# A change to a kernel

A Trainium2 kernel in raw Bass. Each change is traced through the code before it is run; then its result is given, and at the end why.

## The inputs

From the reference program:

~~~python
D_MODEL = 1024
BATCH = 1
SEQ = 1024
DEPTH = 2
N_EVEN = (DEPTH + 1) // 2
N_ODD = DEPTH // 2
MLA_HEADS = 8
MLA_NOPE = 64
MLA_ROPE = 32
MLA_V = 64
MLA_Q_RANK = 256
MLA_KV_RANK = 128
MLA_COLS = MLA_Q_RANK + MLA_KV_RANK + MLA_ROPE
MLA_SCALE = (MLA_NOPE + MLA_ROPE) ** -0.5
Q_BLOCK = 128
GDN_HEADS = 8
GDN_DK = 64
GDN_DV = 64
GDN_CONV = 4
GDN_CHUNK = 64
GDN_QKV = GDN_HEADS * (2 * GDN_DK + GDN_DV)
GDN_COLS = GDN_QKV + 2 * GDN_HEADS + GDN_HEADS * GDN_DV
HY_IN = MLA_COLS + GDN_COLS
HY_MIX = MLA_HEADS * MLA_V + GDN_HEADS * GDN_DV
RET_HEADS = 8
RET_DK = D_MODEL // RET_HEADS
RET_DV = 2 * D_MODEL // RET_HEADS
RET_CHUNK = 128
RET_IN = RET_HEADS * (2 * RET_DK + 2 * RET_DV)
RET_MIX = RET_HEADS * RET_DV
N_GROUPS = 4
EXPERTS_PER_GROUP = 8
N_EXPERTS = N_GROUPS * EXPERTS_PER_GROUP
TOP_K_IN_GROUP = 2
EXPERT_FF = 512
MOE_BLOCK = 128
ROPE_BASE = 10000.0
LN_EPS = 1e-5
RMS_EPS = 1e-6
DEEPNORM_ALPHA = (2.0 * DEPTH) ** 0.25
N_MOD = 6
~~~

The reference program's inputs, by name, type and shape:

~~~text
x: float32 [1, 1024, 1024]
c: float32 [1, 1024]
positions: int32 [1, 1024]
ada_w: float32 [2, 1024, 6144]
ada_b: float32 [2, 6144]
ln_mix_g: float32 [2, 1024]
ln_mix_b: float32 [2, 1024]
ln_ffn_g: float32 [2, 1024]
ln_ffn_b: float32 [2, 1024]
hy_w_in: float32 [1, 1024, 2480]
mla_q_norm: float32 [1, 256]
mla_w_uq: float32 [1, 256, 768]
mla_kv_norm: float32 [1, 128]
mla_w_ukv: float32 [1, 128, 1024]
gdn_conv_w: float32 [1, 4, 1536]
gdn_a_log: float32 [1, 8]
gdn_dt_bias: float32 [1, 8]
gdn_norm: float32 [1, 64]
hy_w_out: float32 [1, 1024, 1024]
ret_w_in: float32 [1, 1024, 6144]
ret_gn_g: float32 [1, 2048]
ret_gn_b: float32 [1, 2048]
ret_w_out: float32 [1, 2048, 1024]
moe_w_group: float32 [2, 1024, 4]
moe_b_group: float32 [2, 4]
moe_w_expert: float32 [2, 1024, 32]
moe_b_expert: float32 [2, 32]
moe_w_gate: float32 [2, 32, 1024, 512]
moe_w_up: float32 [2, 32, 1024, 512]
moe_w_down: float32 [2, 32, 512, 1024]
~~~

## The kernel

This version passes the check below. Parts that the changes do not touch are left out, as marked.

~~~python
import math
from contextlib import ExitStack
import numpy as np
import concourse.bass as bass
from concourse import mybir
from concourse.alu_op_type import AluOpType as ALU
P = 128
D = 1024
T = 1024
NT = T // P
KD = D // P
DEPTH = 2
NMOD = 6
# ... lines 14 to 17 left out
HEADS = 8
# ... lines 19 to 27 left out
RDK, RDV = 128, 256
RET_MIX = HEADS * RDV
# ... lines 30 to 44 left out
FIRST = 2
# ... lines 46 to 52 left out
    def __init__(self, eng, sem, base=0):
        self.eng, self.sem, self.base, self.n = eng, sem, base, 0
# ... lines 55 to 60 left out
class Program:
    def __init__(self, nc, io):
        self.nc, self.io = nc, io
        self.keep = ExitStack()
        self.stages, self.left, self.cleared = 0, [], []
    def sb(self, ctx, name, shape, dt=F32):
        return ctx.enter_context(self.nc.sbuf_tensor(name, shape, dt))
    def ps(self, ctx, name, shape, dt=F32):
        return ctx.enter_context(self.nc.psum_tensor(name, shape, dt))
    def sems(self, ctx, tag, *names):
        while self.cleared and self.cleared[0][0] < self.stages:
            for h in self.cleared.pop(0)[1]:
                self.nc.release_semaphore(h)
        got = [self.nc.alloc_semaphore(f"{tag}_{n}") for n in names]
        ctx.callback(self.left.extend, got)
        return got
    def columns(self, t):
        return self.hT[:, :, t * P:(t + 1) * P]
    def keep_warm(self, pe, bank, n):
        for _ in range(n):
            pe.matmul(bank, self.ident[:, :], self.cos[:, :, :].rearrange("p t f -> p (t f)"), start=True, stop=True,
                      skip_group_check=True)
    def clear_left(self):
        nums = [h.num for h in self.left]
        if nums:
            self.nc.clear_and_free_semaphores(list(self.left))
            self.cleared.append((self.stages, [self.nc.alloc_semaphore(f"cleared_{n}", num=n) for n in nums]))
# ... lines 88 to 93 left out
        return ctx.enter_context(self.nc.Block(no_gpsimd_drain=True))
def ada_panel(io, v, kk):
    layer, m = v // NMOD, v % NMOD
    return io["ada_w"][layer, kk * P:(kk + 1) * P, m * D:(m + 1) * D]
def constants(g, x, hw):
    nc, io = g.nc, g.io
# ... lines 100 to 103 left out
    g.before = g.sb(k, "before", [P, P])
# ... lines 105 to 108 left out
    g.cols = g.sb(k, "cols", [P, P])
# ... lines 110 to 124 left out
        rows = g.sb(ctx, "rows", [P, P])
# ... lines 126 to 141 left out
        w_in = g.sems(ctx, "c", *[f"w_in{i}" for i in range(FIRST * KD)])
# ... lines 143 to 270 left out
    def __init__(self, g, ctx, tag, layer, which, norm=None):
        self.g, self.norm = g, norm
        self.pt = [g.ps(ctx, f"{tag}_pt{i}", [P, 512]) for i in range(2)]
        self.turned, self.act_out, self.dve_out = g.sems(ctx, tag, "turned", "act_out", "dve_out")
        self.shift, self.scale = g.mod[:, layer, 3 * which, :], g.mod[:, layer, 3 * which + 1, :]
        if norm:
            self.plain = self.shift, self.scale
            self.folded, = g.sems(ctx, tag, "folded")
            self.scale = g.sb(ctx, f"{tag}_scale", [P, KD])[:, :]
            self.shift = g.sb(ctx, f"{tag}_shift", [P, KD])[:, :]
# ... lines 281 to 288 left out
        for half, out in enumerate((self.act_out, self.dve_out)):
# ... lines 290 to 299 left out
        for kk in range(4):
# ... lines 301 to 305 left out
        for kk in range(4, 8):
# ... lines 307 to 309 left out
def modulate(g, tag, layer, which):
    nc = g.nc
    with ExitStack() as ctx:
        tiles = [Turn(g, ctx, f"{tag}{i}", layer, which) for i in range(2)]
# ... lines 314 to 324 left out
        def _(dve):
            for t in range(NT):
                tiles[t % 2].vector(dve, t // 2, g.columns(t))
def bc(ap, shape):
    return ap.to_broadcast(list(shape))
class GatedDelta:
# ... lines 331 to 336 stand in the diff
        self.egs = sb("egs", [P, NT, HEADS // 2])
        self.rows_dram = g.nc.dram_tensor("gd_rows", [NT * HEADS, P], F32).ap()
        self.inv_dram = [[g.nc.dram_tensor(f"gd_inv{k}{u}", [P, HEADS * 64], F32).ap() for u in range(2)] for k in range(2)]
        self.low_dram = [g.nc.dram_tensor(f"gd_low{u}", [64, 256], F32).ap() for u in range(2)]
class ConvolveWeights:
    def __init__(self, g, ctx):
        self.w = [ctx.enter_context(g.nc.sbuf_tensor(f"gc_w{u}", [P, KD, P], F32, side="right")) for u in range(2)]
        self.w_in = g.sems(ctx, "gc", "w_in0", "w_in1")
        self.cols = g.io["hy_w_in"][0].rearrange("(k p) n -> p k n", p=P)[:, :, MLA_COLS:MLA_COLS + QKV]
    def load(self, sp, m):
        sp.dma_start(self.w[m % 2][:, :, :], self.cols[:, :, m * P:(m + 1) * P]).then_inc(self.w_in[m % 2], 16)
def gdn_convolve(g, o, d, cw):
    nc, io = g.nc, g.io
    H = HEADS
    NQK = 2 * H * GD // P
    with ExitStack() as ctx:
        w, w_in = cw.w, cw.w_in
        acc = [g.sb(ctx, f"gc_acc{u}", [P, T]) for u in range(2)]
        sq = [g.sb(ctx, f"gc_sq{u}", [P, T]) for u in range(2)]
        rn = [g.sb(ctx, f"gc_rn{u}", [P, T]) for u in range(2)]
# ... lines 357 to 363 left out
        rows = g.sb(ctx, "gc_rows", [NT * H, P])
# ... lines 365 to 390 left out
            def panel(n):
                if n >= LAND:
                    sp.wait_ge(added, n - LAND + 1)
                sp.dma_start(land[n % LAND][:, :], ada_panel(io, NMOD + n // KD, n % KD)).then_inc(land_in[n % LAND], 16)
# ... lines 395 to 582 left out
    def __init__(self, g, ctx):
        self.NA = MLA_COLS + 2 * HEADS
        right = lambda name, n: ctx.enter_context(g.nc.sbuf_tensor("hi_" + name, [P, KD, n], F32, side="right"))
        self.wa, self.wg = right("wa", self.NA), right("wg", HEADS * GD)
        self.w_in, self.gate_w_in = g.sems(ctx, "hi", "w_in", "gate_w_in")
# ... lines 588 to 595 left out
    nc, io = g.nc, g.io
# ... lines 597 to 600 left out
        wa, wg, w_in, gate_w_in = hw.wa, hw.wg, hw.w_in, hw.gate_w_in
# ... lines 602 to 614 left out
        pa = [g.ps(ctx, f"hi_pa{i}", [P, 512]) for i in range(2)]
# ... lines 616 to 643 left out
        STEPS = (NMOD - FIRST) * KD
        PER = STEPS // NT
# ... lines 646 to 799 left out
def attention(g, o, cw):
    nc, io = g.nc, g.io
    NB = T // P
    PAIR = HEADS // 2
    ORDER = (0, 1, 2, 3, 4, 5, 6, 7)
    ITEMS = [(m, i, u) for m in range(PAIR) for i in (ORDER if m % 2 == 0 else ORDER[::-1]) for u in range(2)]
    NI = len(ITEMS)
    STEPS = NI // 2
    PIECES = 6
    halves = [ITEMS[n][1] // 4 + 1 for n in range(NI)]
    halves_before = [sum(halves[:n]) for n in range(NI + 1)]
    with ExitStack() as ctx:
        wk, w_in = o.wk, o.wk_in
# ... lines 813 to 825 left out
        (krok, prepd, kept, qfirst, scored, maxed, probs, turned, pTok, pv, invd, normed, mixd) = g.sems(
            ctx, "at", "krok", "prepd", "kept", "qfirst", "scored", "maxed", "probs", "turned", "pTok",
            "pv", "invd", "normed", "mixd")
# ... lines 829 to 946 left out
        def _(dve):
# ... lines 948 to 974 left out
            for s in range(STEPS):
# ... lines 976 to 982 left out
                for half in range(halves[b]):
                    turned_copy(b, half)
# ... lines 985 to 991 stand in the diff
    with ExitStack() as ctx:
        sb = lambda name, shape, dt=F32: g.sb(ctx, "dr_" + name, shape, dt)
        ring = lambda name, n, shape: [sb(f"{name}{i}", shape) for i in range(n)]
# ... lines 995 to 1006 left out
        vn = sb("vn", [P, H, GD])
        oss, ors = sb("oss", [P, H]), sb("ors", [P, H])
        y = ring("y", 2, [P, H, GD])
        state = sb("state", [P, H // 2, GD])
        bank = [g.ps(ctx, f"dr_b{i}", [P, 512]) for i in range(8)]
        names = ("masks units zeroed diffd decayd hexp turnk turnv kdecd vd ltm ltd atm atd solved turnedx lms "
                 "qgd kgd pmm pmd tw wt tsub ssub low12 s12d kgm xd qgm txm vnd om kvm std osq ossum ossd ori orsd yd yT "
                 "mixd step blank").split()
        S = dict(zip(names, g.sems(ctx, "dr", *names)))
# ... lines 1016 to 1029 left out
        def blocks(n, b, k):
            at = B * (k % 4)
            return d.inv_dram[n][b][B * k:B * k + B, :].rearrange("j (h c) -> h j c", c=64)[:, :, at:at + B]
        @block.sync
        def _(sp):
# ... lines 1035 to 1045 left out
            def low_parts(c):
# ... lines 1047 to 1050 left out
                for k in range(8):
                    at = B * k
# ... lines 1053 to 1081 left out
            for it in TURNS:
# ... lines 1083 to 1086 left out
                if valid(it + 3):
                    low_in(it + 3)
                if valid(it + 2):
                    inverse_in(it + 2)
                if valid(it + 5) and it + 5 >= 2:
# ... lines 1092 to 1097 stand in the diff
            ch = Chain(pool, S["masks"])
            ch.do(pool.memset(state[:, :, :], 0.0))
# ... lines 1100 to 1124 left out
            def joins(c):
                pool.wait_ge(S["blank"], 4)
                pool.wait_ge(S["ltd"], 2 * c + 2)
                for k in range(2):
# ... lines 1129 to 1131 left out
                    for at in range(0, P, 2 * n):
                        to = at % 64 + n
# ... lines 1134 to 1154 left out
        def _(pe):
# ... lines 1156 to 1216 left out
            def solved_values(r):
                wait("xd", 2 * r + 2)
                wait("s12d", r + 1)
                for h in range(H):
                    for i in range(2):
                        q = slice(64 * i, 64 * i + 64)
                        mm = pe.matmul(bank[7][q, h * GD:(h + 1) * GD], SF[r % 2][:, h, q], x[:, h, :], start=True, stop=True,
                                       skip_group_check=True)
                mm.then_inc(S["txm"], 1)
            def scores(b, src, done):
                if src:
                    wait("kdecd", b)
                    wait("vd", b)
# ... lines 1230 to 1235 left out
            def read_out(r):
                wait("vnd", r + 1)
                wait("atd", 2 * r + 2)
# ... lines 1239 to 1244 left out
            def added(r):
                wait("kdecd", r + 1)
                for h in range(H):
# ... lines 1248 to 1253 stand in the diff
                    wait("xd", 2 * r + 4)
                for m in range(4):
# ... lines 1256 to 1259 left out
            for it in TURNS:
# ... lines 1261 to 1265 left out
                if valid(r):
                    predicted(r)
# ... lines 1268 to 1274 stand in the diff
                if valid(l):
                    first_products(l, 1)
# ... lines 1277 to 1279 left out
                if valid(b):
                    scores(b, 0, "atm")
# ... lines 1282 to 1288 stand in the diff
                    last_first(l)
                if valid(b):
# ... lines 1291 to 1294 left out
        def _(act):
# ... lines 1296 to 1300 left out
            def values(b):
                wait("turnv", b + 1)
                if b >= 3:
                    wait("xd", 2 * (b - 2))
                act.copy(f8(v[b % 3]), bank[5][:, :]).then_inc(S["vd"], 1)
# ... lines 1306 to 1471 left out
class Hybrid:
    def __init__(self, g, ctx):
        self.mixT = g.sb(ctx, "mixT0", [P, KD, T])
        self.ab = g.sb(ctx, "gdn_ab", [P, NT, 2 * HEADS])
        self.gate = g.sb(ctx, "gdn_gate", [P, NT, HEADS * GD])
        self.ffn_rows = g.sb(ctx, "ffn1_rows", [2 * KD, P])
        self.ffn_dram = g.nc.dram_tensor("ffn1_rows_dram", [2, D], F32).ap()
        self.ffn_out, self.ffn_in = g.sems(ctx, "ffn1", "out", "in")
# ... lines 1480 to 1482 left out
    def attention_inputs(self, g, ctx):
        self.latT = g.sb(ctx, "latT", [P, 3, T])
        self.wk = g.sb(ctx, "at_wk", [P, HEADS, NOPE])
        self.wk_in, = g.sems(ctx, "at", "wk_in")
# ... lines 1487 to 1492 stand in the diff
        self.g, self.x_dram, self.out_dram = g, x_dram, out_dram
        self.gain_row, self.bias_row = gain, bias
        self.gate = g.mod[:, layer, gate, :]
        sb = lambda name, shape: g.sb(ctx, f"{tag}_{name}", shape)
        self.gate_b = sb("gate_b", [P, D])
        self.gain_b = sb("gain_b", [P, D])
        self.bias_b = sb("bias_b", [P, D])
        self.diag = sb("diag", [P, KD, P])
        if normed:
            self.x_gain, self.x_bias = sb("x_gain", [P, D]), sb("x_bias", [P, D])
        self.x = [sb(f"x{i}", [P, D]) for i in range(self.NX)]
        self.z = [sb(f"z{i}", [P, D]) for i in range(self.NZ)]
        self.stats = sb("stats", [P, 2, 2, 6])
        self.mv = sb("mv", [P, NT, 2])
        self.rstd = sb("rstd", [P, NT])
        self.nmr = sb("nmr", [P, NT])
        names = "rows x_rows x_gained x_done diagd gated gatec zmul zsum stat moments rooted rstdd nmrd normed gained done".split()
        self.S = dict(zip(names, g.sems(ctx, tag, *names)))
        self.x_in = g.sems(ctx, tag, *[f"x_in{i}" for i in range(self.NX)])
        self.stored = g.sems(ctx, tag, *[f"stored{i}" for i in range(self.NZ)])
    def load_rows(self, sp):
        sp.dma_start(self.gain_b[:, :], self.gain_row.partition_broadcast(P)).then_inc(self.S["rows"], 16)
        sp.dma_start(self.bias_b[:, :], self.bias_row.partition_broadcast(P)).then_inc(self.S["rows"], 16)
# ... lines 1516 to 1520 left out
    def store(self, sp, t):
        sp.wait_ge(self.S["done"], t + 1)
        sp.dma_start(self.out_dram[t * P:(t + 1) * P, :], self.z[t % self.NZ][:, :])\
            .then_inc(self.stored[t % self.NZ], 16)
    def first_rows(self, sp):
        if self.normed:
            for out, row in zip((self.x_gain, self.x_bias), self.normed):
                sp.dma_start(out[:, :], row.partition_broadcast(P)).then_inc(self.S["x_rows"], 16)
        self.load_x(sp, 0)
    def traffic(self, sp, router):
        for t in range(NT + 3):
            if 0 < t < NT:
                self.load_x(sp, t)
            if t == 1:
                self.load_rows(sp)
                router.loads(sp)
            if t >= 3:
                self.store(sp, t - 3)
        for i in range(self.NZ):
            sp.wait_ge(self.stored[i], 16 * len(range(i, NT, self.NZ)))
    def gate_diag(self, dve):
        for kk in range(KD):
            dve.tensor_scalar(self.diag[:, kk, :], self.g.ident[:, :], self.gate[:, kk:kk + 1], None, ALU.mult)\
                .then_inc(self.S["diagd"], 1)
    def gate_rows(self, pe, banks):
        pe.wait_ge(self.S["diagd"], KD)
        for half in range(2):
            mm = pe.matmul(banks[:, half * 512:(half + 1) * 512], self.g.ones[:, :],
                           self.diag[:, 4 * half:4 * half + 4, :], start=True, stop=True)
        mm.then_inc(self.S["gated"], 1)
    def gate_copy(self, act, banks):
        act.wait_ge(self.S["gated"], 1)
        act.copy(self.gate_b[:, :], banks[:, :]).then_inc(self.S["gatec"], 1)
# ... lines 1554 to 1567 left out
        S, z = self.S, self.z[t % self.NZ]
# ... lines 1569 to 1573 left out
        for n, cols in enumerate([slice(0, D)] if t < NT - 1 else [slice(0, 512), slice(512, D)]):
# ... lines 1575 to 1593 left out
        S, r = self.S, self.rstd[:, t:t + 1]
# ... lines 1595 to 1600 left out
        S, x = self.S, self.x[t % self.NX][:, :]
# ... lines 1602 to 1608 left out
        S, z = self.S, self.z[t % self.NZ]
# ... lines 1610 to 1616 left out
        S = self.S
# ... lines 1618 to 1629 left out
class Router:
    N = NG + NE
    def __init__(self, g, ctx, tag, layer):
        self.g, self.io, self.layer = g, g.io, layer
        right = lambda name, shape: ctx.enter_context(g.nc.sbuf_tensor(f"{tag}_{name}", shape, F32, side="right"))
        self.w, self.bias = right("w", [P, KD, self.N]), right("bias", [P, self.N])
        self.L = right("L", [P, NT, self.N])
        self.w_in, self.b_in, self.sums, self.copied_first, self.copied, self.back, self.done = g.sems(
            ctx, tag, "w_in", "b_in", "sums", "copied_first", "copied", "back", "done")
    def loads(self, sp):
        io, layer = self.io, self.layer
# ... lines 1641 to 1647 left out
    BATCHES = ((0, 2), (4, 1), (6, 1))
    COLUMNS = (0, 512, 256)
    def place(self, t):
        for n, (first, count) in enumerate(self.BATCHES):
# ... lines 1652 to 1654 left out
    def sum_batch(self, pe, n, bank, turn):
        first, count = self.BATCHES[n]
# ... lines 1657 to 1660 left out
        for kk in range(KD):
# ... lines 1662 to 1667 left out
    def copy_half(self, eng, copy, n, h, rows, bank):
        first, count = self.BATCHES[n]
        row, col = self.place(first + h * count)
        part, cols = slice(row, row + self.N), slice(col, col + count * P)
        eng.wait_ge(self.sums, n + 1)
        copy(rows[part, cols], bank[part, cols]).then_inc(self.copied if n else self.copied_first, 1)
    def turn_batch(self, pe, n, bank, rows):
        first, count = self.BATCHES[n]
# ... lines 1676 to 1685 left out
    def add_bias(self, dve, n, bank):
        first, count = self.BATCHES[n]
        if n == 0:
            dve.wait_ge(self.b_in, 32)
        dve.wait_ge(self.back, n + 1)
        halves = bank[:, :].rearrange("p (h c) -> p h c", h=2)[:, :, first * self.N:(first + count) * self.N]
# ... lines 1692 to 1736 stand in the diff
                if t >= 3:
                    pe.wait_ge(rn.S["zmul"], t - 2)
                if mix_dram is not None:
                    pe.wait_ge(tile_in[t], 16)
                products = [(kk, half) for kk in range(nk) for half in range(2)]
# ... lines 1742 to 1753 stand in the diff
            pe.wait_ge(rn.S["zmul"], NT - 2)
            router.sum_batch(pe, 0, early, rn.turn)
            rn.tensor(pe, NT - 1)
            pe.wait_ge(rn.S["zmul"], NT + 1)
# ... lines 1758 to 1763 left out
        def _(dve):
# ... lines 1765 to 1771 left out
            router.add_bias(dve, 1, back[1])
            router.add_bias(dve, 2, back[2])
        @block.scalar
# ... lines 1775 to 1781 stand in the diff
            rn.turn.scalar(act, NT - 1, g.columns(NT - 1))
# ... lines 1783 to 1793 stand in the diff
        at = off = 0
        for width in (RDK, RDK, RDV, RDV):
            cols = w_dram[:, :, at:at + HEADS * width].rearrange("p k (h n) -> p k h n", n=width)
            self.parts.append((off, width, cols))
            at += HEADS * width
            off += width
    def load(self, sp, h):
        for off, width, cols in self.parts:
            sp.dma_start(self.w[h % 2][:, :, off:off + width], cols[:, :, h, :]).then_inc(self.w_in[h % 2], 16)
# ... lines 1803 to 1808 stand in the diff
    PAIRED = STEPS // 2
    PER = NT // 2
    KH = KD // 2
    HK = RDK // 2
# ... lines 1813 to 1816 left out
    with ExitStack() as ctx:
        sb = lambda name, shape, dt=F32: g.sb(ctx, f"ret_{name}", shape, dt)
        w, w_in = rw.w, rw.w_in
# ... lines 1820 to 1833 left out
        proj = [sb(f"proj{i}", [P, W]) for i in range(4)]
        qkT = [sb(f"qkT{i}", [P, 2, P]) for i in range(2)]
        scores = [sb(f"scores{i}", [P, P]) for i in range(2)]
        state = [sb(f"state{i}", [P, RDV]) for i in range(2)]
        z = [sb(f"z{i}", [P, RDV]) for i in range(4)]
        zT = [sb(f"zT{i}", [P, RDV]) for i in range(4)]
        stats = [sb(f"stats{i}", [P, 6]) for i in range(2)]
        mv = [sb(f"mv{i}", [P, 2]) for i in range(2)]
        rstd = [sb(f"rstd{i}", [P, 1]) for i in range(2)]
        pa, pb, pc, pd = (g.ps(ctx, f"ret_p{n}", [P, 512]) for n in "abcd")
        p_turn = g.ps(ctx, "ret_pturn", [P, 512])
        p_scores = g.ps(ctx, "ret_pscores", [P, 512])
        p_out = g.ps(ctx, "ret_pout", [P, 512])
        p_back = g.ps(ctx, "ret_pback", [P, 512])
        names = ("rows placed rates exps hsums wsums0 wsums one six two_half seven five one_two four_c three_d two_sum three_sum c22 c21 c12 "
                 "taken gated roped turned turnc scored masked out moments logs roots norms gained back backc").split()
        S = dict(zip(names, g.sems(ctx, "ret", *names)))
        stored = g.sems(ctx, "ret", *[f"stored{i}" for i in range(4)])
        block = g.stage(ctx)
        before = lambda s: max(s, 0)
        after = lambda s: s + 1
# ... lines 1855 to 1857 left out
        def first(p, upper):
            return g.hT[:, 0:KH, (2 * p + upper) * P:(2 * p + upper + 1) * P]
        def head_sum(tt, h, n):
            wh, ws = w[h % 2], wsum[h % 2]
# ... lines 1862 to 1864 left out
            return tt(out, a, b, ALU.subtract)
        @block.sync
# ... lines 1867 to 1877 stand in the diff
        @block.gpsimd
        def _(pool):
# ... lines 1880 to 1890 left out
            for h in range(HEADS):
                pool.memset(rate[:, 0, h:h + 1], lg[h]).then_inc(S["placed"], 1)
                pool.memset(rate[:, 1, h:h + 1], -lg[h]).then_inc(S["placed"], 1)
                pool.memset(chunk_decay[:, h:h + 1], math.exp(RDK * lg[h])).then_inc(S["placed"], 1)
# ... lines 1895 to 1920 left out
        def _(pe):
# ... lines 1922 to 1944 left out
            def product_6(Q):
                h, p, wh, ws = parts(Q)
# ... lines 1947 to 1950 left out
            def product_7(Q):
                h, p, wh, ws = parts(Q)
                pe.wait_ge(S["c21"], Q)
                product(pc, hsum[:, 1, :, p, :], ws[:, 1, :, :]).then_inc(S["seven"], 1)
            def product_5(Q):
                h, p, wh, ws = parts(Q)
                pe.wait_ge(S["c12"], Q)
                product(pd, first(p, 1), wh[:, 0:KH, HW:W]).then_inc(S["five"], 1)
            def product_2(Q):
                h, p, wh, ws = parts(Q)
                pe.wait_ge(S["two_sum"], Q + 1)
                product(pa, left(p, 0), wh[:, KH:KD, 0:HW], add=True).then_inc(S["one_two"], 1)
            def product_4(Q):
                h, p, wh, ws = parts(Q)
# ... lines 1965 to 1967 left out
            def product_3(Q):
                h, p, wh, ws = parts(Q)
# ... lines 1970 to 1983 left out
            def output(s):
                t, v = s % NT, proj[s % 4][:, V0:G0]
                pe.wait_ge(S["c21" if s % 2 else "c12"], s // 2 + 1)
# ... lines 1987 to 1996 left out
            def turn_back(s):
                pe.wait_ge(S["gained"], 3 * s + 3)
                pe.wait_ge(S["backc"], before(s))
# ... lines 2000 to 2005 stand in the diff
                    product_1(Q)
# ... lines 2007 to 2013 stand in the diff
                    product_6(Q)
# ... lines 2015 to 2026 left out
                if new:
# ... lines 2028 to 2038 stand in the diff
                    turn_back(e - 1)
        @block.scalar
        def _(act):
            act.dma_start(gain[:, :, :].rearrange("p h n -> p (h n)"), io["ret_gn_g"][0].partition_broadcast(P))\
                .then_inc(S["rows"], 16)
            act.dma_start(bias[:, :, :].rearrange("p h n -> p (h n)"), io["ret_gn_b"][0].partition_broadcast(P))\
                .then_inc(S["rows"], 16)
# ... lines 2046 to 2048 left out
            def take(s):
# ... lines 2050 to 2055 left out
                else:
                    act.wait_ge(S["c21"], s // 2 + 1)
# ... lines 2058 to 2209 left out
    def __init__(self, g, ctx, tag):
        self.weight = g.sb(ctx, f"{tag}_weight", [P, NT, 2])
        self.gate = g.sb(ctx, f"{tag}_gate", [P, D // 2])
        self.gate4 = g.sb(ctx, f"{tag}_gate4", [P, D // 4])
        self.xg = [g.sb(ctx, f"{tag}_xg{u}", [P, SETS, D // 4]) for u in range(UNIT)]
        self.x_in = g.sems(ctx, tag, *[f"x_in{u}" for u in range(UNIT)])
        self.dest = g.sb(ctx, f"{tag}_dest", [P, 2, NBLK], I32)
        self.token = g.sb(ctx, f"{tag}_token", [P, SETS, NBLK + UNIT], I32)
        self.full = g.sb(ctx, f"{tag}_full", [1, NBLK], I32)
        self.expert = g.sb(ctx, f"{tag}_expert", [1, NBLK], I32)
        self.used = g.sb(ctx, f"{tag}_used", [1, 2], I32)
# ... lines 2221 to 2228 left out
def route(g, tag, r, layer, ew, L, x_dram):
    nc, io = g.nc, g.io
    BIG = 99.0
    NH = 4
    with ExitStack() as ctx:
        sb = lambda name, shape, dt=F32: g.sb(ctx, f"{tag}_{name}", shape, dt)
# ... lines 2235 to 2239 left out
        first = sb("first", [P, 2, NT])
# ... lines 2241 to 2256 left out
        B = sb("B", [P, 2, NT, NBLK])
# ... lines 2258 to 2260 left out
        NB = NBLK + UNIT
# ... lines 2262 to 2270 left out
        S = dict(zip(names, g.sems(ctx, tag, *names)))
# ... lines 2272 to 2434 left out
    def __init__(self, g, ctx, tag, x_dram):
        self.gu = g.sb(ctx, f"{tag}_gu{KEPT}", [P, 2, KD, FF])
        self.rows = self.gu[:, :, :, :].rearrange("p a k n -> p (a k n)").rearrange("p (t n) -> p t n", n=D)
        self.x_dram = x_dram
        self.landed, = g.sems(ctx, tag, "x_rows")
    def load(self, sp):
        for t in range(NT):
            sp.dma_start(self.rows[:, t, :], self.x_dram[t * P:(t + 1) * P, :]).then_inc(self.landed, 16)
class ExpertWeights:
    def __init__(self, g, ctx, tag, layer, kept):
        io = g.io
        self.gu = [kept.gu if u == KEPT else g.sb(ctx, f"{tag}_gu{u}", [P, 2, KD, FF]) for u in range(UNIT)]
        self.d = [g.sb(ctx, f"{tag}_d{u}", [P, FF // P, D]) for u in range(UNIT)]
        self.gu_in = g.sems(ctx, tag, *[f"gu_in{u}" for u in range(UNIT)])
        self.d_in = g.sems(ctx, tag, *[f"d_in{u}" for u in range(UNIT)])
        self.gate_w = io["moe_w_gate"][layer].rearrange("e (p k) f -> e p k f", p=P)
        self.up_w = io["moe_w_up"][layer].rearrange("e (p k) f -> e p k f", p=P)
        self.down_w = io["moe_w_down"][layer].rearrange("e (p k) n -> e p k n", p=P)
# ... lines 2453 to 2470 left out
    nc, io = g.nc, g.io
# ... lines 2472 to 2476 left out
        sb = lambda name, shape, dt=F32: g.sb(ctx, f"{tag}_{name}", shape, dt)
# ... lines 2478 to 2486 left out
        pd = [g.ps(ctx, f"{tag}_pd{s}", [P, 512]) for s in range(2)]
        low_gu = pgu[0][:, :].rearrange("p (n c) -> p n c", n=2)
        names = "xt xa gu_a gu_b silu_a silu_b hid_a hid_b hT_a hT_b down_a down_b ya yb asked left cleared gu_free d_free".split()
        S = dict(zip(names, g.sems(ctx, tag, *names)))
# ... lines 2491 to 2747 left out
            def gate_rows(u, used, n):
                reach(dve, slots["stored"][u], (used - 1) * 32)
                for s, (down, done, width) in enumerate((("down_a", "ya", DH), ("down_b", "yb", DQ))):
                    dve.wait_ge(S[down], n)
                    if s and u == 0:
                        dve.sem_inc(S["d_free"], 1)
                    dve.tensor_tensor(y[u][s][:, :], pd[s][:, 0:width], (r.gate if s == 0 else r.gate4)[:, :], ALU.mult)\
                        .then_inc(S[done], 1)
# ... lines 2756 to 2778 left out
def combine(g, tag, r, y_dram, kept, out_dram, layer, ahead=None):
    nc, io = g.nc, g.io
    NR, NB = 4, 3
    with ExitStack() as ctx:
        sb = lambda name, shape: g.sb(ctx, f"{tag}_{name}", shape)
# ... lines 2784 to 2786 left out
        rows = [[sb(f"r{k}_{b}", [P, D]) for b in range(NR)] for k in range(2)]
# ... lines 2788 to 2791 left out
        py = [g.ps(ctx, f"{tag}_py{i}", [P, D]) for i in range(NB)]
        turn = Turn(g, ctx, f"{tag}t", layer + 1, 0, norm=(4, 5)) if ahead else None
        names = "vec_in weighed summed added stat moments rooted rstdd nmrd normed gained done".split()
        S = dict(zip(names, g.sems(ctx, tag, *names)))
        r_in = g.sems(ctx, tag, *[f"r_in{b}" for b in range(NR)])
        stored = g.sems(ctx, tag, *[f"stored{b}" for b in range(NR - 1)])
        stored = stored + ([ahead.last_stored] if ahead else g.sems(ctx, tag, "stored_last"))
# ... lines 2799 to 2893 left out
        def _(pool):
            for t in range(NT):
# ... lines 2896 to 2901 left out
                pool.dma_start(out_dram[t * P:(t + 1) * P, :], z[t % NR][:, :]).then_inc(stored[t % NR], 16)
            for b in range(NR - 1 if ahead else NR):
                pool.wait_ge(stored[b], 16 * (NT // NR))
def moe(g, tag, x_dram, out_dram, layer, logits, router, following=None):
    with ExitStack() as ctx:
# ... lines 2907 to 2913 left out
        ahead = following() if following else None
        combine(g, f"{tag}c", r, g.y_dram, kept, out_dram, layer, ahead)
    return ahead
def turned_rows(g, ctx, tag):
    g.hT = ctx.enter_context(g.nc.sbuf_tensor(f"hT_{tag}", [P, KD, T], F32, side="right"))
def build(nc, io, out):
    g = Program(nc, io)
# ... lines 2921 to 2930 stand in the diff
        hybrid_w = ExitStack()
        hw = HybridWeights(g, hybrid_w)
        g.xin = xctx.enter_context(nc.sbuf_tensor("m0_xin", [P, NT, D], F32, side="right"))
        g.x_in, = g.sems(xctx, "m0", "x_all")
        constants(g, x, hw)
        with ExitStack() as mixer:
# ... lines 2937 to 2946 left out
            with ExitStack() as ctx:
                d = GatedDelta(g, ctx)
# ... lines 2949 to 2969 stand in the diff
_INS = ["x", "c", "positions", "ada_w", "ada_b", "ln_mix_g", "ln_mix_b", "ln_ffn_g", "ln_ffn_b", "hy_w_in",
        "mla_q_norm", "mla_w_uq", "mla_kv_norm", "mla_w_ukv", "gdn_conv_w", "gdn_a_log", "gdn_dt_bias", "gdn_norm",
        "hy_w_out", "ret_w_in", "ret_gn_g", "ret_gn_b", "ret_w_out", "moe_w_group", "moe_b_group", "moe_w_expert",
# ... lines 2973 to 2979 left out
    arrays, io = {}, {}
# ... lines 2981 to 2983 left out
        io[name] = nc.dram_tensor(f"in_{name}_dram", a.shape, _mybir.dt.from_np(a.dtype), kind="ExternalInput").ap()
# ... lines 2985 to 2988 left out
~~~

## The check

Each version is built for the chip and then run in the instruction-level simulator with its race detector on. The run must end, and the outputs must be finite and agree with the reference within bounds. A version can fail by a data race, a semaphore race, a deadlock, NaN or inf, wrong values, a read of memory that it has not written, or a refusal by the build. The simulator fills memory that was never written with NaN and refuses most reads of bytes that still belong to an earlier tile. The race detector takes semaphore waits and drains, with what follows from them, as order. Queue order serves between TensorE's matmuls and transposes, except in the row-tile case below; on another engine it does not order a compute instruction's write after an earlier compute instruction's read, whatever the distance. It also counts as data races, when nothing orders them, two engines on one PSUM bank and 32-partition quadrant, reads included; two matmuls from different row tiles of one tiling mode into one bank and quadrant; and two Pool instructions in which different Q7 cores both read or both write the same 16 partitions, the cores being counted from each operand's start partition. A wait on an engine's compute instruction covers its earlier compute instructions. Most reads of SBUF or PSUM bytes last written under another tensor's name are refused, padding included.

## Change 1, to the kernel above

~~~diff
--- before.py
+++ after.py
@@ -331,6 +331,7 @@
     def __init__(self, g, ctx):
         sb = lambda name, shape: g.sb(ctx, "gd_" + name, shape)
         self.qkvT = sb("qkvT", [P, CT, T])
+        self.out_in = g.sems(ctx, "gd", "out_in0", "out_in1")
         self.beta = sb("beta", [P, NT, HEADS])
         self.gcol = sb("gcol", [P, NT, HEADS])
         self.ek = sb("ek", [P, NT, HEADS])
@@ -985,7 +986,7 @@
                 if a + 2 < NI:
                     normal(a + 2)
                     top(b + 2)
-def delta_rule(g, o, d):
+def delta_rule(g, o, d, out_w):
     nc = g.nc
     H, C, B = HEADS, P, 16
     W = H * GD
@@ -1092,6 +1093,13 @@
                     decays_in(it + 5)
                 if valid(it + 3) and it + 3 >= 2:
                     heads_in(it + 3)
+                if it == NT - 3:
+                    sp.wait_ge(S["turnv"], NT)
+                    out_w.load(sp, 0)
+            sp.wait_ge(S["turnk"], NT)
+            sp.wait_ge(S["atm"], NT)
+            sp.wait_ge(S["kgd"], NT)
+            out_w.load(sp, 1)
             sp.wait_ge(o.ffn_in, 16)
         @block.gpsimd
         def _(pool):
@@ -1248,6 +1256,14 @@
                     mm = pe.matmul(bank[7][part(h), half_cols(h)], kdec[r % 4][:, h, :], vn[:, h, :],
                                    start=True, stop=True, skip_group_check=True)
                 mm.then_inc(S["kvm"], 1)
+            def first_tile(n):
+                if n == 0:
+                    wait("kdecd", NT)
+                    wait("vd", NT)
+                    wait("atd", 2 * NT)
+                wait("mixd", 1)
+                out_w.begin(pe, (bank[4][:, :], bank[5][:, :]), lambda kk: o.mixT[:, kk, 0:P], sum(out_w.BEGUN[:n]),
+                            out_w.BEGUN[n])
             def output_turn(r):
                 wait("yd", 2 * r + 2)
                 if valid(r + 1):
@@ -1268,7 +1284,7 @@
                 if valid(l):
                     second_products(l, 0)
                 if r == NT - 1:
-                    g.keep_warm(pe, bank[0][:, :], 3)
+                    first_tile(0)
                 if valid(r):
                     state_part(r)
                     solved_values(r)
@@ -1282,7 +1298,7 @@
                 if valid(l):
                     second_products(l, 1)
                 if r == NT:
-                    g.keep_warm(pe, bank[0][:, :], 4)
+                    first_tile(1)
                 if valid(r - 1):
                     output_turn(r - 1)
                 if valid(l):
@@ -1487,6 +1503,29 @@
         self.krT = g.sb(ctx, "krT", [ROPE, T])
         self.v = g.sb(ctx, "mla_v", [P, NT, HEADS * VD])
         self.q = g.sb(ctx, "mla_q", [P, NT, HEADS, QD])
+class HybridOut:
+    BEGUN = (5, 4)
+    def __init__(self, g, d):
+        self.w = d.qkvT
+        self.w_in = d.out_in
+        self.rows = g.io["hy_w_out"][0].rearrange("(k p) n -> p k n", p=P)
+    def at(self, kk):
+        return 8 + kk if kk < 4 else kk
+    def load(self, sp, c):
+        to = self.at(4 * c)
+        sp.dma_start(self.w[:, to:to + 4, :], self.rows[:, 4 * c:4 * c + 4, :]).then_inc(self.w_in[c], 16)
+    def need(self, pe, kk):
+        if kk % 4 == 0:
+            pe.wait_ge(self.w_in[kk // 4], 16)
+    def panel(self, kk, cols):
+        return self.w[:, self.at(kk), cols]
+    def begin(self, pe, banks, tile, first, count):
+        for n in range(first, first + count):
+            kk, half = n // 2, n % 2
+            if half == 0:
+                self.need(pe, kk)
+            pe.matmul(banks[half], tile(kk), self.panel(kk, slice(half * 512, (half + 1) * 512)), start=(kk == 0),
+                      stop=False, skip_group_check=True)
 class ResidualNorm:
     def __init__(self, g, ctx, tag, x_dram, out_dram, layer, gate, gain, bias, NX, NZ, turn, normed):
         self.NX, self.NZ, self.turn, self.normed = NX, NZ, turn, normed
@@ -1692,45 +1731,49 @@
         dve.tensor_tensor(self.L[:, first:first + 2 * count, :].rearrange("p (h i) n -> p h i n", h=2),
                           halves.rearrange("p h (i n) -> p h i n", n=self.N),
                           bc(self.bias[:, :].unsqueeze(1).unsqueeze(1), [P, 2, count, self.N]), ALU.add)            .then_inc(self.done, 1)
-def mix_out(g, tag, mixT, nk, w, x_dram, out_dram, layer, router, mix_dram=None, normed=None):
+def mix_out(g, tag, mixT, nk, x_dram, out_dram, layer, router, ahead, mix_dram=None, normed=None):
     nc, io = g.nc, g.io
     with ExitStack() as ctx:
         HELD = NT - 1
         if mix_dram is not None:
-            tiles = g.sb(ctx, f"{tag}_tiles", [P, HELD, nk, P])
-            tile_in = g.sems(ctx, tag, *[f"tile_in{t}" for t in range(NT)])
+            tiles = g.sb(ctx, f"{tag}_tiles", [P, HELD - 1, nk, P])
+            tile_in = [ahead.tile_in] + g.sems(ctx, tag, *[f"tile_in{t}" for t in range(1, NT)])
+            rest = g.sb(ctx, f"{tag}_rest", [P, nk - ahead.EARLY, D])
+            rest_in, = g.sems(ctx, tag, "rest_in")
         turn = Turn(g, ctx, f"{tag}t", layer, 1, norm=(layer, 2 + layer))
         rn = ResidualNorm(g, ctx, tag, x_dram, out_dram, layer, 2, io["ln_mix_g"][layer], io["ln_mix_b"][layer],
                           NX=16 // nk + 1, NZ=16 // nk + 2, turn=turn, normed=normed)
-        ws = g.sb(ctx, f"{tag}_w", [P, nk, D])
         py = [g.ps(ctx, f"{tag}_py{i}", [P, D]) for i in range(3)]
+        if mix_dram is None:
+            py = py[1:] + py[:1]
         logit_rows = rn.diag[:, :, :].rearrange("n k p -> n (k p)")
         proj, = g.sems(ctx, tag, "proj")
-        w_in = g.sems(ctx, tag, *[f"w_in{i}" for i in range(nk // 4)])
         block = g.stage(ctx)
-        wr = w.rearrange("(k p) n -> p k n", p=P)
+        begun = sum(ahead.BEGUN)
         early, late, back = py[2], py[0], (py[1], py[2], py[1])
         def load_tile(eng, t):
             if t >= HELD:
-                eng.wait_ge(proj, t - HELD + 1)
-            eng.dma_start(tiles[:, t % HELD, :, :].rearrange("p k c -> p (k c)"), mix_dram[t]).then_inc(tile_in[t], 16)
+                eng.wait_ge(proj, t - HELD + 2)
+            eng.dma_start(tiles[:, (t - 1) % (HELD - 1), :, :].rearrange("p k c -> p (k c)"), mix_dram[t])\
+                .then_inc(tile_in[t], 16)
         def rows_of(kk, t):
-            return mixT[:, kk, t * P:(t + 1) * P] if mix_dram is None else tiles[:, t % HELD, kk, :]
+            if mix_dram is None:
+                return mixT[:, kk, t * P:(t + 1) * P]
+            return tiles[:, (t - 1) % (HELD - 1), kk, :] if t else ahead.tile(kk)
+        def panel(kk, cols):
+            if mix_dram is not None and kk >= ahead.EARLY:
+                return rest[:, kk - ahead.EARLY, cols]
+            return ahead.panel(kk, cols)
         @block.sync
         def _(sp):
             if mix_dram is not None:
-                load_tile(sp, 0)
-            for c in range(nk // 4):
-                sp.dma_start(ws[:, 4 * c:4 * c + 4, :], wr[:, 4 * c:4 * c + 4, :]).then_inc(w_in[c], 16)
+                sp.dma_start(rest[:, :, :], ahead.out_rows[:, ahead.EARLY:nk, :]).then_inc(rest_in, 16)
             rn.first_rows(sp)
             if mix_dram is not None:
                 load_tile(sp, 1)
             rn.traffic(sp, router)
         @block.tensor
         def _(pe):
-            g.keep_warm(pe, py[1][:, 0:512], 2 if mix_dram is None else 4)
-            rn.gate_rows(pe, py[2])
-            g.keep_warm(pe, py[1][:, 0:512], 2 if mix_dram is None else 5)
             for t in range(NT):
                 if t == 2:
                     pe.wait_ge(rn.S["gatec"], 1)
@@ -1742,12 +1785,19 @@
                 if t == NT - 1:
                     products.sort(key=lambda p: p[1])
                 for n, (kk, half) in enumerate(products):
+                    if t == 0 and n < begun:
+                        continue
+                    if t == 0 and n == nk + 2:
+                        rn.gate_rows(pe, py[2])
                     if t and n == (10 if t < NT - 1 else nk):
                         rn.tensor(pe, t - 1)
-                    if t == 0 and half == 0 and kk % 4 == 0:
-                        pe.wait_ge(w_in[kk // 4], 16)
+                    if t == 0 and half == 0:
+                        if mix_dram is not None and kk == ahead.EARLY:
+                            pe.wait_ge(rest_in, 16)
+                        ahead.need(pe, kk)
                     mm = pe.matmul(py[t % 3][:, half * 512:(half + 1) * 512], rows_of(kk, t),
-                                   ws[:, kk, half * 512:(half + 1) * 512], start=(kk == 0), stop=(kk == nk - 1))
+                                   panel(kk, slice(half * 512, (half + 1) * 512)), start=(kk == 0), stop=(kk == nk - 1),
+                                   skip_group_check=(t == 0))
                     if t == NT - 1 and n == nk - 1:
                         mm.then_inc(proj, 1)
                 mm.then_inc(proj, 1)
@@ -1775,7 +1825,7 @@
         def _(act):
             rn.gate_copy(act, py[2])
             if mix_dram is not None:
-                act.wait_ge(w_in[nk // 4 - 1], 16)
+                act.wait_ge(rest_in, 16)
                 for t in range(2, NT):
                     load_tile(act, t)
             rn.scalar(act)
@@ -1783,11 +1833,22 @@
             for n, bank in ((1, early), (2, late)):
                 for h in range(2):
                     router.copy_half(act, act.copy, n, h, logit_rows, bank)
-class RetentionWeights:
+class RetentionPanels:
     def __init__(self, g, ctx):
+        right = lambda name, shape: ctx.enter_context(g.nc.sbuf_tensor(f"ret_{name}", shape, F32, side="right"))
+        self.w = [right(f"w{u}", [P, KD, 2 * RDK + 2 * RDV]) for u in range(2)]
+        *self.out_in, self.tile_in = g.sems(ctx, "reto", "in0", "in1", "tile")
+class RetentionWeights(HybridOut):
+    BEGUN = (4, 4, 2)
+    FIRST, EARLY = 4, 10
+    def __init__(self, g, ctx, panels):
         self.last_row = ctx.enter_context(g.nc.sbuf_tensor("ret_last_row", [P, D], F32, side="right"))
-        self.w = [ctx.enter_context(g.nc.sbuf_tensor(f"ret_w{u}", [P, KD, 2 * RDK + 2 * RDV], F32, side="right"))
-                  for u in range(2)]
+        self.w = panels.w
+        both = [w[:, :, :].rearrange("p k n -> p (k n)").rearrange("p (k n) -> p k n", n=D) for w in self.w]
+        self.out_panels = [both[0][:, 0:self.FIRST, :], both[1]]
+        self.first_tile = both[0][:, self.FIRST:6, :].rearrange("p k n -> p (k n)").rearrange("p (k c) -> p k c", c=P)
+        self.out_in, self.tile_in = panels.out_in, panels.tile_in
+        self.out_rows = g.io["ret_w_out"][0].rearrange("(k p) n -> p k n", p=P)
         *self.w_in, self.last_stored = g.sems(ctx, "ret", "w_in0", "w_in1", "last_stored")
         w_dram = g.io["ret_w_in"][0].rearrange("(k p) n -> p k n", p=P)
         self.parts = []
@@ -1803,6 +1864,16 @@
     def first_loads(self, sp):
         self.load(sp, 0)
         self.load(sp, 1)
+    def load_out(self, sp, u):
+        cols = slice(self.FIRST, self.EARLY) if u else slice(0, self.FIRST)
+        sp.dma_start(self.out_panels[u], self.out_rows[:, cols, :]).then_inc(self.out_in[u], 16)
+    def need(self, pe, kk):
+        if kk in (0, self.FIRST):
+            pe.wait_ge(self.out_in[kk // self.FIRST], 16)
+    def panel(self, kk, cols):
+        return self.out_panels[0][:, kk, cols] if kk < self.FIRST else self.out_panels[1][:, kk - self.FIRST, cols]
+    def tile(self, kk):
+        return self.first_tile[:, kk, :]
 def retention(g, mix_dram, rw):
     nc, io = g.nc, g.io
     STEPS = HEADS * NT
@@ -1867,11 +1938,17 @@
         def _(sp):
             for s in range(STEPS):
                 h, t, Q = s // NT, s % NT, (s + 4) // 2
-                if s % 2 == 0 and Q % PER == 0 and 2 <= Q // PER + 1 < HEADS:
+                if s % 2 == 0 and Q % PER == 0 and 2 <= Q // PER + 1:
                     sp.wait_ge(S["three_d"], Q)
-                    rw.load(sp, Q // PER + 1)
+                    if Q // PER + 1 < HEADS:
+                        rw.load(sp, Q // PER + 1)
+                    else:
+                        rw.load_out(sp, Q // PER + 1 - HEADS)
                 sp.wait_ge(S["backc"], after(s))
                 sp.dma_start(mix_dram[t][:, h * RDV:(h + 1) * RDV], zT[s % 4][:, :]).then_inc(stored[s % 4], 16)
+                if s == STEPS - 4:
+                    sp.wait_ge(stored[0], 16 * (STEPS // 4 - 1))
+                    sp.dma_start(rw.first_tile.rearrange("p k c -> p (k c)"), mix_dram[0]).then_inc(rw.tile_in, 16)
             for i in range(4):
                 sp.wait_ge(stored[i], 16 * (STEPS // 4))
             sp.wait_ge(rw.last_stored, 2 * 16)
@@ -2000,6 +2077,12 @@
                 for i in range(2):
                     mm = pe.transpose(p_back[:, i * P:(i + 1) * P], z[s % 4][:, i * P:(i + 1) * P], g.ident[:, :])
                 mm.then_inc(S["back"], 1)
+            def first_tile(n):
+                if n == 0:
+                    pe.wait_ge(S["c21"], PAIRED)
+                    pe.wait_ge(S["c12"], PAIRED)
+                    pe.wait_ge(rw.tile_in, 16)
+                rw.begin(pe, (pc[:, :], pd[:, :]), rw.tile, sum(rw.BEGUN[:n]), rw.BEGUN[n])
             for Q in range(PAIRED + 2):
                 new, chunk, e = Q < PAIRED, 1 <= Q <= PAIRED, 2 * Q - 2
                 if new:
@@ -2007,7 +2090,7 @@
                 if Q == 0:
                     g.keep_warm(pe, p_back[:, :], 3)
                 if Q == PAIRED + 1:
-                    g.keep_warm(pe, pb[:, :], 3)
+                    first_tile(1)
                 if chunk:
                     turn(e)
                 if new:
@@ -2028,11 +2111,11 @@
                     product_2(Q)
                     product_4(Q)
                 if Q == PAIRED:
-                    g.keep_warm(pe, pb[:, :], 3)
+                    first_tile(0)
                 if chunk:
                     output(e + 1)
                 if Q == PAIRED + 1:
-                    g.keep_warm(pe, pb[:, :], 2)
+                    first_tile(2)
                 if new:
                     product_3(Q)
                 if Q >= 2:
@@ -2921,10 +3004,13 @@
     x = io["x"].rearrange("b s d -> (b s) d")
     x1, x2, x3 = (nc.dram_tensor(n, [T, D], F32).ap() for n in ("x1", "x2", "x3"))
     g.y_dram = nc.dram_tensor("expert_rows", [PAIRS, D], F32).ap()
-    mix0, ffn0, mix1, ffn1, logits0, logits1 = (ExitStack() for _ in range(6))
+    mix0, ffn0, mix1, ffn1, logits0, logits1, out1 = (ExitStack() for _ in range(7))
+    routers = []
     def retention_ahead():
+        routers.append(Router(g, logits1, "f1l", 1))
+        panels = RetentionPanels(g, out1)
         turned_rows(g, mix1, "mix1")
-        return RetentionWeights(g, mix1)
+        return RetentionWeights(g, mix1, panels)
     with g.keep:
         xctx = ExitStack()
         turned_rows(g, mix0, "mix0")
@@ -2949,21 +3035,23 @@
                 gdn_convolve(g, o, d, cw)
                 convolve_w.close()
                 mix0.close()
-                delta_rule(g, o, d)
-            router = Router(g, logits0, "f0l", 0)
-            turned_rows(g, ffn0, "ffn0")
-            mix_out(g, "mo0", o.mixT, KD, io["hy_w_out"][0], x, x1, 0, router)
+                out_w = HybridOut(g, d)
+                delta_rule(g, o, d, out_w)
+                router = Router(g, logits0, "f0l", 0)
+                turned_rows(g, ffn0, "ffn0")
+                mix_out(g, "mo0", o.mixT, KD, x, x1, 0, router, out_w)
         ffn0.close()
         ahead = moe(g, "f0", x1, x2, 0, logits0, router, retention_ahead)
         with ExitStack() as mixer:
             mix_dram = nc.dram_tensor("mix1", [NT, P, RET_MIX], F32).ap()
             retention(g, mix_dram, ahead)
             mix1.close()
-            router = Router(g, logits1, "f1l", 1)
+            router, = routers
             turned_rows(g, ffn1, "ffn1")
-            mix_out(g, "mo1", None, RET_MIX // P, io["ret_w_out"][0], x2, x3, 1, router, mix_dram,
+            mix_out(g, "mo1", None, RET_MIX // P, x2, x3, 1, router, ahead, mix_dram,
                     (io["ln_ffn_g"][0], io["ln_ffn_b"][0]))
         ffn1.close()
+        out1.close()
         moe(g, "f1", x3, out.rearrange("b s d -> (b s) d"), 1, logits1, router)
     g.clear_left()
     nc.all_engine_barrier()
~~~

### Trace

1. Hunks in order.
 - `GatedDelta`: two semaphores `out_in0/1`.
 - `delta_rule` sync: two DMAs of `hy_w_out` into `qkvT`, behind `turnv`, `turnk`, `atm`, `kgd`.
 - `delta_rule` tensor: `first_tile` puts 5+4 products into `bank[4]`, `bank[5]` in place of `keep_warm` on `bank[0]`.
 - `HybridOut`: index map, loads and `begin`.
 - `mix_out`: `ws`, `w_in` and warmups go; `tiles` shrinks to `HELD - 1` = 6 slots; `rest`, `rest_in` and a rotated `py` are new; `load_tile` waits for a different `proj`; `gate_rows` moves into t=0; the scalar queue waits for `rest_in`.
 - `RetentionPanels`/`RetentionWeights`: panels in `out1`, views of `w0`, `w1`, semaphores.
 - `retention`: `load_out`, the tile DMA, `first_tile` in `pc`, `pd`.
 - `build`: lifetimes of `d`, the router and the panels.

2. `HybridOut` indices. CT is 12 (1536/128). `at(kk)` gives 8..11 for kk 0..3 (value tiles) and 4..7 for kk 4..7 (key tiles). `BEGUN` = (5,4) covers n = 0..8, so kk 0..3 in full and kk 4 half 0. `need` waits `w_in[0]` at n=0 and `w_in[1]` at n=8, which falls in `first_tile(1)`. The rest of kk 4 to 7 run later on the same queue, after that wait. The indices hold.

3. Does load 0 overwrite live values? `sp.wait_ge(S["turnv"], NT)`; `values(b)` waits `turnv` b+1, so the count is one per tile and NT means every value transpose is done. At it=5, `low_in(8)` and `heads_in(8)` are invalid, and `inverse_in(7)` has already been issued. No printed later sync work is held back. Lines 1083-1086 are left out. For load 1, the step per tile of `atm` and `kgd` is in lines left out too, so nothing printed contradicts NT.

4. Banks 4 and 5. `first_tile(0)` waits `kdecd` NT, `vd` NT, `atd` 2*NT; `values` shows bank 5 emptied under `vd`, and `read_out` counts `atd` in twos. In `mix_out`, two `pt` banks come first, so the three `py` pairs are 2-3, 4-5, 6-7; `py = py[1:] + py[:1]` makes `py[0]` 4-5. The partial sums therefore continue in place. `start=(kk == 0)` clears each bank once, as the PSUM page requires of a group's first matmul.

5. `gate_rows` placement. At t=0, n = nk+2 is 10 against begun 9 in the first layer, and 18 against 10 in the second. Both are reached, and t=2 still waits `gatec` before `py[2]` is reused. This closes.

6. Retention geometry. `w` has 8*768 = 6144 floats per partition, six rows of 1024. `out_panels[0]` takes rows 0..3 of w0, `first_tile` rows 4..5 (2048 = 16*128), and `out_panels[1]` all six of w1 (kk 4..9). `rest` holds kk 10..15. Disjoint and complete.

7. Retention loads. s=52 gives Q=28, index 8, so `load_out(0)` follows `three_d` 28: head 6 is finished with w0. s=60 gives Q=32 and `load_out(1)` follows `three_d` 32. At s=60 the tile DMA waits `stored[0]` 240. Tile 0 is stored at s=0,8,..,56, all on `stored[0]`, and s=56 is the fifteenth store. Could the store of s=60 supply part of the count? Its source `zT[0]` is a ring of four, so its writer must already have waited for store 56; that line is left out, but reuse of the slot requires it.

8. Could `first_tile(0)` wait for ever on `tile_in`? The DMA needs `backc` 61, so `turn_back(60)`. At Q=32, e=62 and the printed tail is `turn_back(e - 1)`, i.e. 61. The even call precedes it in count order, and the printed lines from `product_2` to the tail contain none, so 60 stands in the earlier left-out lines of that iteration. PE reaches `first_tile(0)` after it. No cycle here.

9. Right-side stack: router, panels, `hT_mix1`, `last_row`; `mix1` pops the last two, `ffn1` pushes and pops, then `out1` closes. Order holds. In the second `mix_out`, 56+64 KiB of tiles and weights becomes 48+24 plus 48 of panels, the same 120 KiB.

10. `load_tile` in the second layer. Slots are `(t - 1) % 6`; t=7 takes slot 0, last used by t=1. `eng.wait_ge(proj, t - HELD + 2)` gives `proj` >= 2 for t=7 (it was 1 when slot 0 held tile 0). PE raises `proj` once at the end of t=0 and once at the end of t=1; the extra increment occurs only at t=NT-1. The wait is thus correct for reuse: the last matmul of t=1. Who issues that load? The scalar queue: `for t in range(2, NT): load_tile(act, t)` and only then `rn.scalar(act)`.

11. Does the end of t=1 depend on that queue? In t=1's product loop, `if t and n == (10 if t < NT - 1 else nk): rn.tensor(pe, t - 1)` runs `rn.tensor(pe, 0)` at product 10 of 32, ahead of the matmul that raises `proj` to 2. `rn.tensor` turns the normalised row tile 0 through `Turn`. The normalisation chain is named `stat moments rooted rstdd nmrd normed`; its root, by the name, is the Sqrt the Trainium skill's ScalarE page assigns to ScalarE, and `rstd` with `nmr` are the scale and bias of an ACTIVATE. The bodies are left out, but the printed scalar queue has only `rn.scalar(act)` as the place for that work on ordinary tiles.

12. Follow it: ACT does `gate_copy` (PE t=0, n=18 supplies `gated`), passes `rest_in`, issues tiles 2..6, and stops at tile 7 for `proj` >= 2. PE finishes t=0 (`proj` = 1), runs ten products of t=1 and stops in `rn.tensor(pe, 0)`, waiting for tile 0's normalised rows. DVE has the moments of tile 0, but the root is behind ACT's wait. ACT waits for PE and PE for ACT. Under the old count, `proj` >= 1 came at the end of t=0, where `if t and` skips `rn.tensor`, so no cycle existed. The first layer has no `load_tile` and escapes.

13. Weighing. Slot maps, panel views, bank identity and lifetimes appear sound, with hidden counts in step 3 as a lesser doubt. The cycle of steps 10 to 12 lies on every schedule, since both queues are in order; one unseen link is that tile 0's normalisation uses ScalarE through `rn.scalar`, which the names strongly indicate. The forecast is a deadlock in the second `mix_out`, at tile 7's load.

Verdict before the run: it deadlocks (chance of passing: 9 in 100).

### Result

The version read memory that it had not written, or went out of bounds.

~~~text
RuntimeError: Attempt to read data for psum tensor mo0_py1 (id: 35) accessed memory that's potentially conflicting with
  - dr_b5 (line 69, 
~~~

## Trying a fix

The reader is `mo0_py1`; the conflicting owner is `dr_b5`, and 69 is the `psum_tensor` line of `Program.ps`; the rest is cut. Step 4 checked the banks, not the names. With two `pt` banks first, `mo0_py1` spans banks 4 and 5, and the rotation makes it `py[0]`. `begin` did n 0 to 8, so `mix_out` resumes at n=9, kk 4, half 1: bank 5, `start` false, an accumulation reading bytes written as `dr_b5`. The change's `first_tile` handover set this off; `ret_pc`, `ret_pd` into `mo1_py0` repeats it. One tensor must span both stages; because `combine` fills all eight banks, the second is allocated in `mixer`. Steps 10 to 12 likely show next, so tile 7's load leaves ACT for `traffic`, after the first store.

~~~diff
--- before.py
+++ after.py
@@ -1010,5 +1010,6 @@
         y = ring("y", 2, [P, H, GD])
         state = sb("state", [P, H // 2, GD])
-        bank = [g.ps(ctx, f"dr_b{i}", [P, 512]) for i in range(8)]
+        bank = [out_w.py[:, (i - 4) * 512:(i - 3) * 512] if i in (4, 5) else g.ps(ctx, f"dr_b{i}", [P, 512])
+                for i in range(8)]
         names = ("masks units zeroed diffd decayd hexp turnk turnv kdecd vd ltm ltd atm atd solved turnedx lms "
                  "qgd kgd pmm pmd tw wt tsub ssub low12 s12d kgm xd qgm txm vnd om kvm std osq ossum ossd ori orsd yd yT "
@@ -1567,5 +1568,5 @@
                 sp.dma_start(out[:, :], row.partition_broadcast(P)).then_inc(self.S["x_rows"], 16)
         self.load_x(sp, 0)
-    def traffic(self, sp, router):
+    def traffic(self, sp, router, late=None):
         for t in range(NT + 3):
             if 0 < t < NT:
@@ -1576,4 +1577,6 @@
             if t >= 3:
                 self.store(sp, t - 3)
+            if t == 3 and late:
+                late()
         for i in range(self.NZ):
             sp.wait_ge(self.stored[i], 16 * len(range(i, NT, self.NZ)))
@@ -1744,7 +1747,5 @@
         rn = ResidualNorm(g, ctx, tag, x_dram, out_dram, layer, 2, io["ln_mix_g"][layer], io["ln_mix_b"][layer],
                           NX=16 // nk + 1, NZ=16 // nk + 2, turn=turn, normed=normed)
-        py = [g.ps(ctx, f"{tag}_py{i}", [P, D]) for i in range(3)]
-        if mix_dram is None:
-            py = py[1:] + py[:1]
+        py = [ahead.py] + [g.ps(ctx, f"{tag}_py{i}", [P, D]) for i in (1, 2)]
         logit_rows = rn.diag[:, :, :].rearrange("n k p -> n (k p)")
         proj, = g.sems(ctx, tag, "proj")
@@ -1772,5 +1773,5 @@
             if mix_dram is not None:
                 load_tile(sp, 1)
-            rn.traffic(sp, router)
+            rn.traffic(sp, router, (lambda: load_tile(sp, HELD)) if mix_dram is not None else None)
         @block.tensor
         def _(pe):
@@ -1827,5 +1828,5 @@
             if mix_dram is not None:
                 act.wait_ge(rest_in, 16)
-                for t in range(2, NT):
+                for t in range(2, HELD):
                     load_tile(act, t)
             rn.scalar(act)
@@ -1912,5 +1913,6 @@
         mv = [sb(f"mv{i}", [P, 2]) for i in range(2)]
         rstd = [sb(f"rstd{i}", [P, 1]) for i in range(2)]
-        pa, pb, pc, pd = (g.ps(ctx, f"ret_p{n}", [P, 512]) for n in "abcd")
+        pa, pb = (g.ps(ctx, f"ret_p{n}", [P, 512]) for n in "ab")
+        pc, pd = rw.py[:, 0:512], rw.py[:, 512:D]
         p_turn = g.ps(ctx, "ret_pturn", [P, 512])
         p_scores = g.ps(ctx, "ret_pscores", [P, 512])
@@ -3037,4 +3039,5 @@
                 mix0.close()
                 out_w = HybridOut(g, d)
+                out_w.py = g.ps(ctx, "mo0_py0", [P, D])
                 delta_rule(g, o, d, out_w)
                 router = Router(g, logits0, "f0l", 0)
@@ -3045,4 +3048,5 @@
         with ExitStack() as mixer:
             mix_dram = nc.dram_tensor("mix1", [NT, P, RET_MIX], F32).ap()
+            ahead.py = g.ps(mixer, "mo1_py0", [P, D])
             retention(g, mix_dram, ahead)
             mix1.close()
~~~

Both stages now write and accumulate under one name. Each stage still totals eight banks: two shared plus six. Tile 7 goes out on the sync queue once tile 0 is done and stored, and `proj` 2 then needs only loads already issued, so ACT is free for tile 0's root. The risks are left-out lines that use `bank[4]`, `bank[5]`, `pc` or `pd` in a way a slice cannot serve, and a fault in the retention handover not yet reached. Chance of passing: 77 in 100.

The patched version passed the check.

The run confirms that the shared tensor ends the refused read. For that fault the patch only quiets the check: the matmuls and sums stay as they were. The patched version was not run on a chip. The second layer's handover and tile 7's move were not tested alone, and the cycle rests on the left-out `rn.scalar`. "done and stored" is too strong: `store` issues its DMA without waiting for it. Tile 7's load now also queues behind that store.

## Why change 1 failed

The deciding rule is the check's: most reads of bytes last written under another tensor's name are refused, an accumulating matmul's such as this one among them. Before the change, `mix_out` began each sum in its own `py` with `start=(kk == 0)`, so no sum crossed stages. The refusal is the checker's: by the Trainium skill's PSUM page the written-bits belong to physical PSUM and aliasing tensors share them, so by that rule a matmul under the new name adds to the sum begun under the old one.

The trace in hindsight. Step 4 went wrong. It concluded "The partial sums therefore continue in place." That is right for the bytes and for the written-bits, but the name was not checked, although the printed `g.ps` lines show different tensors. Step 13 repeated the error with "bank identity and lifetimes appear sound".

The cycle of steps 10 to 12 belongs to the second `mix_out`. The first runs earlier, so even a certain deadlock in the second could not be met first. It was never reached, so the verdict "it deadlocks" named a fault that the run did not show. The patched version does not have that arrangement: `for t in range(2, HELD)` takes tile 7 off the scalar queue, and `late()` issues it from sync at t = 3. Its passing neither proves nor refutes the cycle.

The counts in steps 2, 6 and 10 hold.

To carry over. When a later stage reads bytes that an earlier stage wrote, an accumulating matmul included, check that they were last written under the same tensor, slices of it included. Matching bank numbers do not satisfy this checker. Of two faults that would be met while the kernel runs, expect the one in the earlier stage to show first.
